# Start-up loads of the hybrid trunk kernel: activations split in four with their own semaphores, constants waited for later, first weight unit issued early, weight-load loops adjusted

A Trainium2 kernel in raw Bass, reviewed for correctness before it was run.

## The reference

~~~python
import jax
import jax.numpy as jnp
from jax import lax
import numpy as np
D_MODEL = 1024
BATCH = 1
SEQ = 512
DEPTH = 2
N_EVEN = (DEPTH + 1) // 2
N_ODD = DEPTH // 2
F32 = jnp.float32
NORM_EPS = 1e-6
D_FF = 2816
CONV_WIDTH = 4
LRU_WIDTH = D_MODEL // 2
LRU_BLOCKS = 8
LRU_BLOCK = LRU_WIDTH // LRU_BLOCKS
LRU_C = 8.0
RWKV_WIDTH = D_MODEL // 2
RWKV_HEADS = 8
RWKV_HEAD_DIM = RWKV_WIDTH // RWKV_HEADS
DECAY_RANK = 64
ICLR_RANK = 64
GATE_RANK = 128
RWKV_GN_EPS = 64e-5
SHIFT_WIDTH = 3 * RWKV_WIDTH + DECAY_RANK + ICLR_RANK + GATE_RANK
AB_IN = 2 * LRU_WIDTH + SHIFT_WIDTH
AB_MIX = LRU_WIDTH + RWKV_WIDTH
DN_HEADS = 8
DN_HEAD_DIM = 128
DN_WIDTH = DN_HEADS * DN_HEAD_DIM
DN_CHUNK = 64
C_IN = 4 * DN_WIDTH + 2 * DN_HEADS
kernel_name = 'hybrid_rglru_rwkv7_gdn_macaron'
def rmsnorm(x, w, eps=NORM_EPS):
    xf = x.astype(F32)
    y = xf * lax.rsqrt(jnp.mean(xf * xf, axis=-1, keepdims=True) + eps)
    return (y * w.astype(F32)).astype(x.dtype)
def swiglu(x, w_gate, w_up, w_down):
    return (jax.nn.silu(x @ w_gate) * (x @ w_up)) @ w_down
def causal_dwconv(x, w):
    k_w = w.shape[0]
    s = x.shape[1]
    xp = jnp.pad(x, ((0, 0), (k_w - 1, 0), (0, 0)))
    return sum(w[j] * xp[:, j:j + s] for j in range(k_w))
def token_shift(x):
    return jnp.pad(x[:, :-1], ((0, 0), (1, 0), (0, 0)))
def rg_lru(x, gate_a_w, gate_a_b, gate_x_w, gate_x_b, a_param):
    b, s, _ = x.shape
    xb = x.reshape(b, s, LRU_BLOCKS, LRU_BLOCK)
    r = jax.nn.sigmoid(jnp.einsum('bsgi,gij->bsgj', xb, gate_a_w).reshape(b, s, LRU_WIDTH) + gate_a_b)
    i = jax.nn.sigmoid(jnp.einsum('bsgi,gij->bsgj', xb, gate_x_w).reshape(b, s, LRU_WIDTH) + gate_x_b)
    log_a = -LRU_C * r.astype(F32) * jax.nn.softplus(-a_param.astype(F32))
    a = jnp.exp(log_a)
    u = jnp.sqrt(-jnp.expm1(2.0 * log_a)) * (i * x).astype(F32)
    def combine(c1, c2):
        a1, b1 = c1
        a2, b2 = c2
        return a1 * a2, a2 * b1 + b2
    _, h = lax.associative_scan(combine, (a, u), axis=1)
    return h.astype(x.dtype)
def rwkv7_time_mix(p, w0, w2, a0, a2, g2, k_k, k_a, r_k, ln_w, ln_b):
    b, s, _ = p.shape
    R = RWKV_WIDTH
    r = p[..., :R]
    k = p[..., R:2 * R]
    v = p[..., 2 * R:3 * R]
    o1 = 3 * R
    wl = p[..., o1:o1 + DECAY_RANK]
    al = p[..., o1 + DECAY_RANK:o1 + DECAY_RANK + ICLR_RANK]
    gl = p[..., o1 + DECAY_RANK + ICLR_RANK:]
    w_log = -jax.nn.softplus(-(w0 + jnp.tanh(wl) @ w2)) - 0.5
    decay = jnp.exp(-jnp.exp(w_log.astype(F32)))
    a = jax.nn.sigmoid(a0 + al @ a2)
    g = jax.nn.sigmoid(gl) @ g2
    def heads(t):
        return t.astype(F32).reshape(b, s, RWKV_HEADS, RWKV_HEAD_DIM)
    kk = heads(k * k_k)
    kk = kk / jnp.maximum(jnp.sqrt(jnp.sum(kk * kk, axis=-1, keepdims=True)), 1e-12)
    k_mod = k * (1.0 + (a - 1.0) * k_a)
    def time_major(t):
        return jnp.moveaxis(t, 1, 0)
    xs = (time_major(heads(r)), time_major(heads(decay)), time_major(heads(k_mod)),
          time_major(heads(v)), time_major(kk), time_major(heads(a)))
    def step(state, inp):
        r_t, w_t, k_t, v_t, kk_t, a_t = inp
        sa = jnp.einsum('bhvk,bhk->bhv', state, kk_t)
        state = (state * w_t[:, :, None, :]
                 - sa[..., None] * (kk_t * a_t)[:, :, None, :]
                 + v_t[..., None] * k_t[:, :, None, :])
        return state, jnp.einsum('bhvk,bhk->bhv', state, r_t)
    state0 = jnp.zeros((b, RWKV_HEADS, RWKV_HEAD_DIM, RWKV_HEAD_DIM), F32)
    _, y = lax.scan(step, state0, xs)
    y = jnp.moveaxis(y, 0, 1)
    mean = jnp.mean(y, axis=-1, keepdims=True)
    var = jnp.mean(jnp.square(y - mean), axis=-1, keepdims=True)
    yn = ((y - mean) * lax.rsqrt(var + RWKV_GN_EPS)).reshape(b, s, R) * ln_w + ln_b
    bonus = jnp.sum(heads(r) * heads(k_mod) * r_k.astype(F32), axis=-1, keepdims=True) * heads(v)
    return (yn + bonus.reshape(b, s, R)).astype(p.dtype) * g
def mixer_ab(h, w_in, conv_w, conv_b, ga_w, ga_b, gx_w, gx_b, a_param, mu,
             w0, w2, a0, a2, g2, k_k, k_a, r_k, ln_w, ln_b, w_out):
    z = h @ w_in
    L = LRU_WIDTH
    lru_x = z[..., :L]
    lru_gate = z[..., L:2 * L]
    shift_in = z[..., 2 * L:]
    xc = causal_dwconv(lru_x, conv_w) + conv_b
    y_a = rg_lru(xc, ga_w, ga_b, gx_w, gx_b, a_param) * jax.nn.gelu(lru_gate)
    p = shift_in + mu * (token_shift(shift_in) - shift_in)
    y_b = rwkv7_time_mix(p, w0, w2, a0, a2, g2, k_k, k_a, r_k, ln_w, ln_b)
    return jnp.concatenate([y_a, y_b], axis=-1) @ w_out
def gated_delta_rule_chunked(q, k, v, g, beta):
    b, s, nh, dk = q.shape
    dv = v.shape[-1]
    C = DN_CHUNK
    n = s // C
    def chunks(t):
        t = jnp.moveaxis(t.astype(F32), 2, 1)
        return t.reshape(t.shape[:2] + (n, C) + t.shape[3:])
    q, k, v, g, beta = chunks(q), chunks(k), chunks(v), chunks(g), chunks(beta)
    gc = jnp.cumsum(g, axis=-1)
    causal = jnp.tril(jnp.ones((C, C), bool))
    strict = jnp.tril(jnp.ones((C, C), bool), -1)
    decay = jnp.exp(jnp.where(causal, gc[..., :, None] - gc[..., None, :], -jnp.inf))
    kk = jnp.einsum('bhnid,bhnjd->bhnij', k, k)
    A = jnp.where(strict, beta[..., :, None] * kk * decay, 0.0)
    eye = jnp.eye(C, dtype=F32)
    rhs = jnp.concatenate([v * beta[..., None], k * (beta * jnp.exp(gc))[..., None]], axis=-1)
    sol = lax.linalg.triangular_solve(A + eye, rhs, left_side=True, lower=True, unit_diagonal=True)
    u = sol[..., :dv]
    w = sol[..., dv:]
    attn = jnp.einsum('bhnid,bhnjd->bhnij', q, k) * decay
    q_dec = q * jnp.exp(gc)[..., None]
    k_dec = k * jnp.exp(gc[..., -1:] - gc)[..., None]
    chunk_decay = jnp.exp(gc[..., -1])
    xs = tuple(jnp.moveaxis(t, 2, 0) for t in (u, w, q_dec, k_dec, attn, chunk_decay))
    def step(state, inp):
        u_c, w_c, qd_c, kd_c, at_c, cd_c = inp
        v_new = u_c - jnp.einsum('bhck,bhkv->bhcv', w_c, state)
        o = jnp.einsum('bhck,bhkv->bhcv', qd_c, state) + jnp.einsum('bhij,bhjv->bhiv', at_c, v_new)
        state = state * cd_c[..., None, None] + jnp.einsum('bhck,bhcv->bhkv', kd_c, v_new)
        return state, o
    _, o = lax.scan(step, jnp.zeros((b, nh, dk, dv), F32), xs)
    o = jnp.moveaxis(o, 0, 2).reshape(b, nh, s, dv)
    return jnp.moveaxis(o, 1, 2)
def l2norm(t, eps=1e-6):
    tf = t.astype(F32)
    return tf * lax.rsqrt(jnp.sum(tf * tf, axis=-1, keepdims=True) + eps)
def mixer_c(h, w_in, conv_w, A_log, dt_bias, norm_w, w_out):
    b, s, _ = h.shape
    W = DN_WIDTH
    z = h @ w_in
    qkv = jax.nn.silu(causal_dwconv(z[..., :3 * W], conv_w))
    gate = z[..., 3 * W:4 * W].reshape(b, s, DN_HEADS, DN_HEAD_DIM)
    beta = jax.nn.sigmoid(z[..., 4 * W:4 * W + DN_HEADS].astype(F32))
    alpha = z[..., 4 * W + DN_HEADS:].astype(F32)
    g = -jnp.exp(A_log.astype(F32)) * jax.nn.softplus(alpha + dt_bias.astype(F32))
    q = l2norm(qkv[..., :W].reshape(b, s, DN_HEADS, DN_HEAD_DIM)) * (DN_HEAD_DIM ** -0.5)
    k = l2norm(qkv[..., W:2 * W].reshape(b, s, DN_HEADS, DN_HEAD_DIM))
    v = qkv[..., 2 * W:].reshape(b, s, DN_HEADS, DN_HEAD_DIM)
    o = gated_delta_rule_chunked(q, k, v, g, beta)
    o = rmsnorm(o, norm_w) * jax.nn.silu(gate.astype(F32))
    return o.reshape(b, s, W).astype(h.dtype) @ w_out
def setup_inputs(seed: int = 0) -> dict:
    key = jax.random.key(seed)
    ks = iter(jax.random.split(key, 48))
    def nrm(shape, scale):
        return jax.random.normal(next(ks), shape, F32) * scale
    def unif(shape, lo, hi):
        return jax.random.uniform(next(ks), shape, F32, lo, hi)
    E, O, D = N_EVEN, N_ODD, D_MODEL
    a_pow = unif((E, LRU_WIDTH), 0.9, 0.999)
    a_base = a_pow ** (1.0 / LRU_C)
    dt = jnp.exp(unif((O, DN_HEADS), float(np.log(1e-3)), float(np.log(1e-1))))
    return {
        'x': nrm((BATCH, SEQ, D), 1.0),
        'ffn_norm': 1.0 + nrm((DEPTH, 2, D), 0.02),
        'ffn_w_gate': nrm((DEPTH, 2, D, D_FF), D ** -0.5),
        'ffn_w_up': nrm((DEPTH, 2, D, D_FF), D ** -0.5),
        'ffn_w_down': nrm((DEPTH, 2, D_FF, D), D_FF ** -0.5),
        'mix_norm': 1.0 + nrm((DEPTH, D), 0.02),
        'final_norm': 1.0 + nrm((D,), 0.02),
        'ab_w_in': nrm((E, D, AB_IN), D ** -0.5),
        'lru_conv_w': nrm((E, CONV_WIDTH, LRU_WIDTH), CONV_WIDTH ** -0.5),
        'lru_conv_b': nrm((E, LRU_WIDTH), 0.02),
        'lru_gate_a_w': nrm((E, LRU_BLOCKS, LRU_BLOCK, LRU_BLOCK), LRU_BLOCK ** -0.5),
        'lru_gate_a_b': nrm((E, LRU_WIDTH), 0.02),
        'lru_gate_x_w': nrm((E, LRU_BLOCKS, LRU_BLOCK, LRU_BLOCK), LRU_BLOCK ** -0.5),
        'lru_gate_x_b': nrm((E, LRU_WIDTH), 0.02),
        'lru_a_param': jnp.log(a_base) - jnp.log1p(-a_base),
        'rwkv_mu': unif((E, SHIFT_WIDTH), 0.0, 1.0),
        'rwkv_w0': unif((E, RWKV_WIDTH), -6.0, -1.0),
        'rwkv_w2': nrm((E, DECAY_RANK, RWKV_WIDTH), 0.1 * DECAY_RANK ** -0.5),
        'rwkv_a0': nrm((E, RWKV_WIDTH), 0.1),
        'rwkv_a2': nrm((E, ICLR_RANK, RWKV_WIDTH), ICLR_RANK ** -0.5),
        'rwkv_g2': nrm((E, GATE_RANK, RWKV_WIDTH), GATE_RANK ** -0.5),
        'rwkv_k_k': 0.85 + nrm((E, RWKV_WIDTH), 0.02),
        'rwkv_k_a': 1.0 + nrm((E, RWKV_WIDTH), 0.02),
        'rwkv_r_k': nrm((E, RWKV_HEADS, RWKV_HEAD_DIM), 0.1),
        'rwkv_ln_w': 1.0 + nrm((E, RWKV_WIDTH), 0.02),
        'rwkv_ln_b': nrm((E, RWKV_WIDTH), 0.02),
        'ab_w_out': nrm((E, AB_MIX, D), AB_MIX ** -0.5),
        'c_w_in': nrm((O, D, C_IN), D ** -0.5),
        'dn_conv_w': nrm((O, CONV_WIDTH, 3 * DN_WIDTH), CONV_WIDTH ** -0.5),
        'dn_A_log': jnp.log(unif((O, DN_HEADS), 1.0, 16.0)),
        'dn_dt_bias': dt + jnp.log(-jnp.expm1(-dt)),
        'dn_norm': 1.0 + nrm((O, DN_HEAD_DIM), 0.02),
        'c_w_out': nrm((O, DN_WIDTH, D), DN_WIDTH ** -0.5),
    }
def reference(x, ffn_norm, ffn_w_gate, ffn_w_up, ffn_w_down, mix_norm, final_norm,
              ab_w_in, lru_conv_w, lru_conv_b, lru_gate_a_w, lru_gate_a_b, lru_gate_x_w,
              lru_gate_x_b, lru_a_param, rwkv_mu, rwkv_w0, rwkv_w2, rwkv_a0, rwkv_a2,
              rwkv_g2, rwkv_k_k, rwkv_k_a, rwkv_r_k, rwkv_ln_w, rwkv_ln_b, ab_w_out,
              c_w_in, dn_conv_w, dn_A_log, dn_dt_bias, dn_norm, c_w_out):
    for l in range(DEPTH):
        i = l // 2
        x = x + 0.5 * swiglu(rmsnorm(x, ffn_norm[l, 0]), ffn_w_gate[l, 0], ffn_w_up[l, 0], ffn_w_down[l, 0])
        h = rmsnorm(x, mix_norm[l])
        if l % 2 == 0:
            x = x + mixer_ab(h, ab_w_in[i], lru_conv_w[i], lru_conv_b[i], lru_gate_a_w[i],
                             lru_gate_a_b[i], lru_gate_x_w[i], lru_gate_x_b[i], lru_a_param[i],
                             rwkv_mu[i], rwkv_w0[i], rwkv_w2[i], rwkv_a0[i], rwkv_a2[i],
                             rwkv_g2[i], rwkv_k_k[i], rwkv_k_a[i], rwkv_r_k[i], rwkv_ln_w[i],
                             rwkv_ln_b[i], ab_w_out[i])
        else:
            x = x + mixer_c(h, c_w_in[i], dn_conv_w[i], dn_A_log[i], dn_dt_bias[i], dn_norm[i], c_w_out[i])
        x = x + 0.5 * swiglu(rmsnorm(x, ffn_norm[l, 1]), ffn_w_gate[l, 1], ffn_w_up[l, 1], ffn_w_down[l, 1])
    return rmsnorm(x, final_norm)
_drawn_inputs = setup_inputs
def setup_inputs(seed=0):
    import zlib
    import numpy as np
    out = dict(_drawn_inputs(seed))
    spreads = {}
    factors = {'ffn_norm': 3.126,
     'final_norm': 8.993,
     'lru_gate_a_b': 64.0,
     'lru_gate_x_b': 64.0,
     'rwkv_w2': 8.0,
     'rwkv_a0': 3.888,
     'rwkv_k_k': 23.712,
     'rwkv_k_a': 6.165,
     'rwkv_ln_w': 17.071,
     'rwkv_ln_b': 18.062,
     'dn_norm': 33.212,
     'lru_conv_b': 3.229}
    for name, (base, spread) in spreads.items():
        noise = np.random.default_rng([zlib.crc32(name.encode()), seed]).standard_normal(out[name].shape)
        drawn = base * np.exp(spread * noise) if base else spread * noise
        out[name] = jnp.asarray(drawn.astype(out[name].dtype))
    for name, factor in factors.items():
        out[name] = (out[name] * factor).astype(out[name].dtype)
    return out
~~~

## The kernel before

This version passed the check below.

Parts that the change does not touch are left out, as marked.

~~~python
from contextlib import ExitStack, contextmanager
import concourse.bass as bass
import numpy as np
from concourse import mybir
ALU = mybir.AluOpType
ACT = mybir.ActivationFunctionType
F32 = mybir.dt.float32
F32R = mybir.dt.float32r
P = 128
SEQ = 512
D_MODEL = 1024
D_FF = 2816
KB = D_MODEL // P
FB = D_FF // P
HALF_FB = FB // 2
AB_BLOCKS = 22
C_BLOCKS = 32
AB_ORDER = [*range(8), 20, 21, *range(12, 20), *range(8, 12)]
CHUNK = 64
NCHUNK = SEQ // CHUNK
TT = SEQ // P
HEADS = 8
RING = 4
SPLIT = 2
UNIT = HALF_FB * P
EPS = 1e-6
DECAY_C = float(np.exp(-0.5))
PARAMS = {}
# ... lines 29 to 38 left out
NPARAM = sum(n for _, n in PARAMS.values())
CONSTS = ["ident", "ones", "ones_half", "upper", "strict", "pair1", "pair2", "pair4", "pair8", "pair16", "pair32"]
NCONST = len(CONSTS) * P + SEQ
# ... lines 42 to 97 left out
def hybrid_trunk_kernel(nc, x, params, const, w_gate, w_up, w_down, ab_in, ab_out, lru_a, lru_x,
                        rwkv_wa, rwkv_g, c_in, c_tail, c_out, out, plan=("ffn0", "ab", "ffn1", "ffn2", "c", "ffn3")):
    units, base = [], {}
    for phase in plan:
# ... lines 102 to 108 left out
        else:
            first, last, count = (ab_in, ab_out, AB_BLOCKS) if phase == "ab" else (c_in, c_out, C_BLOCKS)
            units += [(first[b], KB * P) for b in range(count)]
            units += [(last[m], KB * P) for m in range(KB)]
    n_units = len(units)
    norm_of = {phase: n for n, phase in enumerate(plan)}
    n_norms = len(plan) + 1
    norm_cols = []
    for phase in plan:
        if phase.startswith("ffn"):
            norm_cols.append(PARAMS["ffn_norm"][0] + int(phase[3]) * KB)
        else:
            norm_cols.append(PARAMS["mix_norm"][0] + (0 if phase == "ab" else KB))
    norm_cols.append(PARAMS["final_norm"][0])
    ffn_index = {phase: n for n, phase in enumerate(q for q in plan if q.startswith("ffn"))}
    with ExitStack() as ctx:
        arena_words = 53180
        ctx.enter_context(nc.sbuf_tensor("arena", [P, arena_words], F32))
# ... lines 127 to 131 left out
        Q = 4 * SEQ
        X_AT = 0
        H_AT = X_AT + KB * SEQ
        ACT_AT = H_AT + 2 * KB * SEQ
        RAW_AT = ACT_AT + 2 * FB * SEQ
        WS_AT = RAW_AT + RING * UNIT
        TMP_AT = WS_AT + 2 * SPLIT * UNIT
        RSTD_AT = TMP_AT + 4 * SEQ
        ACC_AT = RSTD_AT + SEQ
        CONST_AT = ACC_AT + SEQ
        PARAM_AT = CONST_AT + NCONST
        X = at("X", X_AT, [P, KB, SEQ])
        H = at("H", H_AT, [P, 2, KB, SEQ], F32R)
        H_PARTS = (H[:, 0], H[:, 1])
        HF = at("HF", H_AT, [P, KB, SEQ])
        A = at("A", ACT_AT, [P, 2, FB, SEQ], F32R)
        RAW = at("RAW", RAW_AT, [P, RING, UNIT])
        WS = at("WS", WS_AT, [P, 2, SPLIT, UNIT], F32R)
        GS = at("GS", TMP_AT, [P, 2, SEQ])
        US = at("US", TMP_AT + 2 * SEQ, [P, 2, SEQ])
        RSTD = at("RSTD", RSTD_AT, [P, SEQ])
        ACC = at("ACC", ACC_AT, [P, SEQ])
        CST = at("CST", CONST_AT, [P, NCONST])
        PRM = at("PRM", PARAM_AT, [P, NPARAM])
        def con(name):
            i = CONSTS.index(name) * P
            return CST[:, i:i + P]
        def par(name, i=0):
            c = PARAMS[name][0] + i
            return PRM[:, c:c + 1]
        BANK = [ctx.enter_context(nc.psum_tensor(f"bank{i}", [P, SEQ], F32)) for i in range(8)]
        GATE, UP, DOWN, SQ = BANK[0:2], BANK[2:4], BANK[4:6], BANK[6]
        def sem(name):
            return ctx.enter_context(nc.semaphore(name))
        landed = sem("params_landed")
        w_landed = [sem(f"weights_landed{s}") for s in range(RING)]
        hi_ready = sem("weights_hi_ready")
        lo_ready = sem("weights_lo_ready")
        unit_done = sem("unit_done")
        def pair_of(name):
            return [sem(f"{name}{b}") for b in range(2)]
        gs_ready, us_ready, silu_ready = pair_of("gs_ready"), pair_of("us_ready"), pair_of("silu_ready")
        prod_ready, ahi_ready, act_ready = pair_of("prod_ready"), pair_of("ahi_ready"), pair_of("act_ready")
        x_ready, sq_ready, acc_ready = pair_of("x_ready"), pair_of("sq_ready"), pair_of("acc_ready")
        hw_ready, hhi_ready, h_ready = pair_of("hw_ready"), pair_of("hhi_ready"), pair_of("h_ready")
        sum_ready, rms_ready, rstd_ready = sem("sum_ready"), sem("rms_ready"), sem("rstd_ready")
        acc_clear = sem("acc_clear")
        out_ready, stored = sem("out_ready"), sem("stored")
        vec_step, act_step = sem("vec_step"), sem("act_step")
        block = ctx.enter_context(nc.Block())
# ... lines 182 to 185 left out
        XC, GG = quad("XC", ACT_AT), quad("GG", ACT_AT + Q)
        RG, IG = quad("RG", ACT_AT + 2 * Q), quad("IG", ACT_AT + 3 * Q)
        LA, LU = quad("LA", ACT_AT + 4 * Q), quad("LU", ACT_AT + 5 * Q)
        SIG, AL = quad("SIG", ACT_AT), quad("AL", ACT_AT + 2 * Q)
        CUM, CPRE = quad("CUM", ACT_AT + 3 * Q), quad("CPRE", ACT_AT + 4 * Q)
        PINV = quad("PINV", ACT_AT + 5 * Q)
        LOW = at("LOW", ACT_AT + 7 * Q, [P, 2, SEQ])
        LW = at("LW", ACT_AT + 7 * Q + 2 * SEQ, [P, 2, 4, P])
        WA2 = at("WA2", ACT_AT + 6 * Q, [P, SEQ])
        KF, VF, RF = quad("KF", ACT_AT + 8 * Q), quad("VF", ACT_AT + 9 * Q), quad("RF", ACT_AT + 10 * Q)
        BV, T2, YI = quad("BV", H_AT + Q), quad("T2", H_AT + 2 * Q), quad("YI", H_AT + 3 * Q)
        KKSQ = quad("KKSQ", ACT_AT + 5 * Q)
        KH = quad("KH", H_AT + 3 * Q)
        KT, BT, VT, GT = (quad("KT", ACT_AT + 3 * Q), quad("BT", ACT_AT), quad("VT", ACT_AT + Q),
                          quad("GT", ACT_AT + 6 * Q))
        XTL, XTH = quad("XTL", ACT_AT + 5 * Q), quad("XTH", ACT_AT + 9 * Q)
        MBT = at("MBT", WS_AT, [P, HEADS, SEQ])
        SH = at("SH", ACT_AT + 2 * Q, [P, NCHUNK, 4, CHUNK])
        YF, DF = quad("YF", ACT_AT + 3 * Q), quad("DF", ACT_AT + 9 * Q)
        YA = quad("YA", H_AT)
        MIX_HI = at("MIX_HI", ACT_AT, [P, KB, SEQ], F32R)
        MIX_LO = at("MIX_LO", ACT_AT + 4 * Q, [P, KB, SEQ], F32R)
        INV = [{k: at(f"{k}{b}", RAW_AT + (5 * b + n) * SEQ, [P, TT, P]) for n, k in enumerate(("TT", "TM", "XX", "XT", "IU"))}
               for b in range(2)]
        TKM = [at(f"TKM{b}", TMP_AT + b * SEQ, [P, TT, P]) for b in range(2)]
        MKM = [at(f"MKM{b}", TMP_AT + (2 + b) * SEQ, [P, TT, P]) for b in range(2)]
        TMPQ = quad("TMPQ", TMP_AT)
        PAD = at("PAD", TMP_AT, [P, 2, 516])
        DIFF = at("DIFF", TMP_AT + 2 * 516, [P, SEQ])
        SPARE_AT = (PARAM_AT + NPARAM + 7) // 8 * 8
        G2 = at("G2", SPARE_AT, [P, SEQ])
        SMALL = at("SMALL", SPARE_AT + SEQ, [P, 16, 4])
        PEND = at("PEND", SPARE_AT + SEQ + 64, [P, 4, NCHUNK])
        SDEC = at("SDEC", SPARE_AT + SEQ + 96, [P, 4, CHUNK])
        LRU_SCALE = SMALL[:, 15, :]
        LRU_NSCALE = SMALL[:, 14, :]
# ... lines 222 to 232 left out
        x1_mm, x1_read, token_mm, token_read = pair_of("x1_mm"), pair_of("x1_read"), pair_of("token_mm"), pair_of("token_read")
        tm_ready, u_mm, iu_ready, xx_mm, xx_read = (pair_of("tm_ready"), pair_of("u_mm"), pair_of("iu_ready"),
                                                    pair_of("xx_mm"), pair_of("xx_read"))
        predict_mm, predict_added, solve_mm, solve_read, state_mm, state_ready = (sem("predict_mm"), sem("predict_added"), sem("solve_mm"), sem("solve_read"),
                                                    sem("state_mm"), sem("state_ready"))
# ... lines 238 to 240 left out
        pool_step = sem("pool_step")
        mixer_done = {"ab": sem("ab_core_done"), "c": sem("c_core_done")}
        def xt_of(h):
            return (XTL, XTH)[h // 4][:, h % 4, :].rearrange("p (t c) -> p t c", t=TT)
        QC, KC = at("QC", ACT_AT, [P, HEADS, SEQ]), at("KC", ACT_AT + 2 * Q, [P, HEADS, SEQ])
        VC, GC_ = at("VC", ACT_AT + 4 * Q, [P, HEADS, SEQ]), at("GATEC", ACT_AT + 6 * Q, [P, HEADS, SEQ])
        SQT = at("SQT", ACT_AT + 8 * Q, [P, 4, 2, SEQ])
        ATT = at("ATT", ACT_AT + 8 * Q, [P, HEADS, TT, P])
        DT, DS = at("DT", ACT_AT + 10 * Q, [P, 2, TT, P]), at("DS", ACT_AT + 10 * Q + 2 * SEQ, [P, 2, TT, P])
        KBETA, EROW = at("KBETA", TMP_AT, [P, 2, SEQ]), at("EROW", TMP_AT + 2 * SEQ, [P, 2, SEQ])
        XTC, KDT = at("XTC", H_AT, [P, HEADS, TT, P]), at("KDT", H_AT + 2 * Q, [P, HEADS, TT, P])
        VTK = at("VTK", WS_AT, [P, HEADS, TT, P])
        SC = at("SC", ACT_AT + 4 * Q, [P, 2, HEADS, P])
        CT = at("CT", SPARE_AT, [P, KB, 2 * HEADS])
        CTS = at("CTS", SPARE_AT + P, [P, 2, KB, 2 * HEADS], F32R)
        TL = at("TL", SPARE_AT + 3 * P, [P, 20, TT, HEADS])
        CD = at("CD", SPARE_AT + 3 * P + 640, [P, HEADS, NCHUNK])
        TF = at("TF", TMP_AT + 4 * SEQ - SEQ, [P, SEQ])
        BETA, GSUM, KDEC = TL[:, 0], TL[:, 1], TL[:, 2]
# ... lines 260 to 266 left out
        kq_mm, att_ready, qk_scaled = (pair_of(k) for k in ("kq_mm", "att_ready", "qk_scaled"))
        inv_base = {"ab": 0, "c": HEADS // 2 if "ab" in plan else 0}
        mat_base = 4 * inv_base["c"]
        used = {k: v if "ab" in plan else 0 for k, v in (
            ("conv_ready", 4), ("silu_done", 4), ("norm_sum_mm", 4), ("inv_norm_ready", 1), ("small_mm", 8), ("decay_ready", 1), ("predict_mm", 14), ("predict_added", 14), ("solve_mm", 8), ("solve_read", 8), ("state_mm", 7), ("state_ready", 7), ("out_mm", 4), ("out_read", 4), ("out_sq_mm", 4), ("out_sq_ready", 4), ("mixed_ready", 4), ("mixed_hi", 4), ("mixed_lo", 4), ("token_mm", 8), ("token_read", 8), ("pad_zero", 2), ("small_weights", 96), ("z_read", 22))}
        def tiles(ap):
            return ap.unsqueeze(1).to_broadcast([P, TT, P])
        def flat(t):
            return t[:, :, :].rearrange("p a b -> p (a b)")
        def last_use(eng, phase):
            if phase.startswith("ffn"):
                for j in range(2):
                    eng.wait_ge(us_ready[j], (ffn_index[phase] + 1) * (FB // 2))
            else:
                eng.wait_ge(z_read, AB_BLOCKS if phase == "ab" else used["z_read"] + C_BLOCKS)
        @block.sync
        def _(sp):
            def load(u, slot, src, cols):
                if fits(u - RING + 1):
                    sp.wait_ge(lo_ready, u - RING + 1)
                sp.dma_start(RAW[:, slot, 0:cols], src).then_inc(w_landed[slot], 16)
            sp.dma_start(X[:, :, :], x).then_inc(landed, 16)
            sp.dma_start(PRM[:, :], params).then_inc(landed, 16)
            sp.dma_start(CST[:, :], const).then_inc(landed, 16)
            for phase in plan:
                u0 = base[phase]
                if phase.startswith("ffn"):
                    n = int(phase[3])
                    for j in range(4):
                        load(u0 + j, (u0 + j) % RING, *units[u0 + j])
                    with sp.Fori(1, FB // 2) as i:
                        for j in range(4):
                            src = (w_gate, w_up)[j % 2][n, 2 * i + j // 2]
                            load(u0 + 4 * i + j, (u0 + j) % RING, src, KB * P)
                    u1 = u0 + 2 * FB
                    with sp.Fori(0, KB // 2) as i:
                        for j in range(4):
                            src = w_down[n, 2 * i + j // 2, :, (j % 2) * UNIT:(j % 2 + 1) * UNIT]
                            load(u1 + 4 * i + j, (u1 + j) % RING, src, UNIT)
                else:
                    count = AB_BLOCKS if phase == "ab" else C_BLOCKS
                    for j in range(count + KB):
                        if phase == "ab" and j == RING:
                            sp.wait_ge(unit_done, u0)
                            for half in range(2):
                                rows = slice(half * CHUNK, (half + 1) * CHUNK)
                                sp.wait_ge(pad_zero, 1)
                                for k, w in enumerate((lru_a, lru_x)):
                                    sp.dma_start(LW[rows, k, :, rows], w[half]).then_inc(small_weights, 16)
                            sp.dma_start(WA2[:, :], rwkv_wa).then_inc(small_weights, 16)
                            sp.dma_start(G2[:, :], rwkv_g).then_inc(small_weights, 16)
                        if phase == "c" and j == RING:
                            sp.wait_ge(unit_done, u0)
                            sp.dma_start(CT[:, :, :], c_tail).then_inc(small_weights, 16)
                        if j == count:
                            for s in range(2):
                                sp.wait_ge(xx_mm[s], 9 * (inv_base[phase] + HEADS // 2))
                        load(u0 + j, (u0 + j) % RING, *units[u0 + j])
            for m in range(KB):
                sp.wait_ge(out_ready, m + 1)
                sp.dma_start(out[m], HF[:, m, :]).then_inc(stored, 16)
            sp.wait_ge(stored, 16 * KB)
        @block.tensor
        def _(pe):
            def unit(bank, c, i, src, rows, first, last, norm=None, ready=None):
                s = c % SPLIT
                pe.wait_ge(lo_ready, c + 4 * i + 1)
                for j, r in enumerate(rows):
                    cols = slice(j * P, (j + 1) * P)
                    if norm is not None:
                        pe.wait_ge(h_ready[r % 2], KB // 2 * norm + r // 2 + 1)
                    if ready is not None:
                        ready(r)
                    pe.matmul(bank[:, :], WS[:, 0, s, cols], src[0][:, r, :], start=first and j == 0, stop=False)
                    pe.matmul(bank[:, :], WS[:, 0, s, cols], src[1][:, r, :], start=False, stop=False)
                    mm = pe.matmul(bank[:, :], WS[:, 1, s, cols], src[0][:, r, :],
                                   start=False, stop=last and j == len(rows) - 1)
                mm.then_inc(unit_done, 1)
            def norm_sum(n):
                pe.wait_ge(acc_ready[0], 4 * (n + 1))
                pe.wait_ge(acc_ready[1], 3 * (n + 1))
                pe.wait_ge(sq_ready[1], 4 * (n + 1))
                if n:
                    pe.wait_ge(rms_ready, n)
                pe.matmul(SQ[:, :], con("ones"), ACC[:, :], start=True, stop=False)
                pe.matmul(SQ[:, :], con("ones"), US[:, 1, :], start=False, stop=True).then_inc(sum_ready, 1)
            def ffn_up(phase, i, j, with_sum=False):
                q = ffn_index[phase] * (FB // 2)
                c = base[phase] + 2 * j
                if fits(q + i):
                    pe.wait_ge(gs_ready[j], q + i)
                unit(GATE[j], c, i, H_PARTS, range(KB), True, True, norm=norm_of[phase])
                if with_sum:
                    norm_sum(norm_of[phase])
                if fits(q + i):
# ... lines 362 to 374 left out
            def pe_inverse_level(q, l, masked, gy=0):
# ... lines 376 to 386 left out
                for s in range(2):
                    pe.wait_ge(iu_ready[s], 5 * q + l + 1)
                    if l == 0 and gy:
                        pe.wait_ge(token_read[s], gy)
                    if l < 4:
                        for j in range(TT):
                            mm = pe.matmul(BANK[4 * s][:, j * P:(j + 1) * P], INV[s]["XT"][:, j, :], INV[s]["IU"][:, j, :],
                                           start=True, stop=True)
                        mm.then_inc(xx_mm[s], 1)
                    for j in range(TT):
                        mm = pe.matmul(BANK[4 * s + 1][:, j * P:(j + 1) * P], INV[s]["IU"][:, j, :], INV[s]["XT"][:, j, :],
                                       start=True, stop=True)
                    mm.then_inc(xx_mm[s], 1)
            def mix_out(phase, ready):
                count = AB_BLOCKS if phase == "ab" else C_BLOCKS
                for m in range(KB):
                    pe.wait_ge(x_ready[m % 2], KB // 2 * (norm_of[phase] + 1) + m // 2)
                    unit(DOWN[m % 2], base[phase] + count + m, 0, (MIX_HI, MIX_LO), range(KB), True, True,
                         ready=ready if m == 0 else None)
            pe.wait_ge(landed, 48)
            for phase in plan:
                if phase.startswith("ffn"):
                    ffn_up(phase, 0, 0, with_sum=True)
                    ffn_up(phase, 0, 1)
                    with pe.Fori(1, FB // 2) as i:
                        for j in range(2):
                            ffn_up(phase, i, j)
                    for j in range(2):
                        pe.wait_ge(act_ready[j], (ffn_index[phase] + 1) * (FB // 2))
                    with pe.Fori(0, KB // 2) as i:
                        for j in range(2):
                            ffn_down(phase, i, j)
                if phase == "ab":
                    n, u0 = norm_of[phase], base[phase]
                    for t in range(AB_BLOCKS):
# ... lines 422 to 426 left out
                        if t in (8, 10):
                            k = (t - 8) // 2
                            pe.wait_ge(conv_ready, 4)
                            pe.wait_ge(small_weights, 16 * 6)
                            if k:
                                pe.wait_ge(gate_read, 4)
                            for b in range(4):
                                pe.matmul(BANK[2 + b][:, :], LW[:, k, b, :], XC[:, b, :],
                                          start=True, stop=True).then_inc(gate_mm, 1)
                        if t >= AB_BLOCKS - 2:
                            k = t - (AB_BLOCKS - 2)
                            rows = slice(k * CHUNK, (k + 1) * CHUNK)
                            pe.wait_ge(low_ready, 1)
                            for b in range(4):
                                pe.wait_ge(gate_read if k == 0 else low_read, 8 if k == 0 else b + 1)
                                pe.matmul(BANK[2 + b][:, :], WA2[rows, b * P:(b + 1) * P], LOW[rows, 0, :],
                                          start=True, stop=True).then_inc(small_mm, 1)
                    for b in range(4):
# ... lines 445 to 447 left out
                    for b in range(4):
                        pe.wait_ge(low_read, 5 + b)
                        pe.wait_ge(bon_in, b + 1)
                        pe.matmul(BANK[2 + b][:, :], con("ones_half"), T2[:, b, :], start=True, stop=True).then_inc(bon_mm, 1)
                    for k, (src, need) in enumerate(((VF, 0), (KH, 3), (PINV, 6))):
                        if need:
                            pe.wait_ge(fm_ready, need)
# ... lines 455 to 553 left out
                    for b in range(4):
                        pe.matmul(BANK[b][:, :], G2[:, b * P:(b + 1) * P], LOW[:, 1, :], start=True, stop=True).then_inc(g_mm, 1)
                    def branch_split(r):
                        if r < 4:
# ... lines 558 to 563 left out
                if phase == "c":
# ... lines 565 to 606 left out
                    pe.wait_ge(gtok_ready, 2)
                    def rows(h, q):
                        s = h % 2
                        if q > q0:
# ... lines 611 to 710 left out
        def _(act):
            def split_hi(c, i):
                cols = units[c][1]
                act.wait_ge(w_landed[c % RING], 16 * (c // RING + i + 1))
                if fits(c + 4 * i - SPLIT + 1):
                    act.wait_ge(unit_done, c + 4 * i - SPLIT + 1)
                act.activation(WS[:, 0, c % SPLIT, 0:cols], RAW[:, c % RING, 0:cols], ACT.Copy).then_inc(hi_ready, 1)
            def residual(n, i, j):
                act.wait_ge(x_ready[j], KB // 2 * n + i + 1)
                if j == 0 and fits(KB // 2 * n + i):
                    act.wait_ge(acc_ready[0], KB // 2 * n + i)
                if j == 1 and fits(3 * n + i):
                    act.wait_ge(acc_ready[1], 3 * n + i)
                    if n:
# ... lines 725 to 742 left out
            def act_inverse(q, finals):
# ... lines 744 to 746 left out
                                   ACT.Copy).then_inc(x1_read[s], 1)
                for l in range(5):
                    for s in range(2):
                        if l < 4:
                            act.wait_ge(xx_mm[s], 9 * q + 2 * l + 1)
                            act.activation(INV[s]["XX"][:, :, :], BANK[4 * s][:, :].rearrange("p (t c) -> p t c", t=TT),
                                           ACT.Copy).then_inc(xx_read[s], 1)
                        act.wait_ge(xx_mm[s], 9 * q + 2 * l + (2 if l < 4 else 1))
                        dst = INV[s]["XT"][:, :, :] if l < 4 else finals[s]
                        act.activation(dst, BANK[4 * s + 1][:, :].rearrange("p (t c) -> p t c", t=TT),
                                       ACT.Copy).then_inc(xx_read[s], 1)
            def act_gate(h):
                act.wait_ge(z_read, used["z_read"] + 24 + h + 1)
                act.activation(GC_[:, h, :], GC_[:, h, :], ACT.Silu).then_inc(gate_c, 1)
            step = Steps(act, act_step)
            act.wait_ge(landed, 48)
            split_hi(0, 0)
            split_hi(1, 0)
            for i in range(KB // 2):
                for j in range(2):
                    residual(0, i, j)
            for phase in plan:
                root(norm_of[phase])
                if phase.startswith("ffn"):
                    def up(i, j):
                        split_hi(base[phase] + 2 * j + 2, i)
                        ffn_act(phase, i, j)
                        split_hi(base[phase] + 2 * j + 3, i)
                        ffn_hi(phase, i, j)
                    def down(i, j):
                        for k in range(2):
                            split_next(base[phase] + 2 * FB + 2 * j + 2 + k, i)
                        residual(norm_of[phase] + 1, i, j)
                    def split_next(c, i):
                        if isinstance(i, int):
                            c, i = c + 4 * i, 0
                        if not isinstance(i, int) or c < n_units:
                            split_hi(c, i)
                    with act.Fori(0, FB // 2 - 1) as i:
                        for j in range(2):
# ... lines 787 to 789 left out
                    for j in range(2):
                        split_hi(up_last + 2 * j + 2, 0)
                        ffn_act(phase, i, j)
                        split_hi(up_last + 2 * j + 3, 0)
                        ffn_hi(phase, i, j)
                    with act.Fori(0, KB // 2 - 1) as i:
                        for j in range(2):
                            down(i, j)
                    for j in range(2):
                        down(KB // 2 - 1, j)
                if phase == "ab":
                    n, u0 = norm_of[phase], base[phase]
                    ap = PRM[:, PARAMS["lru_a_param"][0]:PARAMS["lru_a_param"][0] + 4]
                    step.link(act.activation(SMALL[:, 0, :], ap, ACT.Abs))
                    act.activation(SMALL[:, 1, :], SMALL[:, 0, :], ACT.Exp, scale=-1.0).then_inc(sp_act, 1)
                    act.wait_ge(sp_vec, 1)
                    act.activation(SMALL[:, 3, :], SMALL[:, 2, :], ACT.Ln).then_inc(sp_act, 1)
                    for t in range(AB_BLOCKS):
                        if t + 2 < AB_BLOCKS:
                            split_hi(u0 + t + 2, 0)
                        if 4 <= t < 8:
                            act.wait_ge(z_read, t + 1)
# ... lines 812 to 850 left out
                    act.activation(TMPQ[:, :, :], TMPQ[:, :, :], ACT.Exp, scale=-0.5,
                                   bias=float(10 * np.log(2.0))).then_inc(inv_norm_ready, 1)
                    act.wait_ge(unit_done, u0 + AB_BLOCKS)
                    for b in range(4):
                        act.activation(YA[:, b, :], GG[:, b, :], ACT.Copy).then_inc(ya_kept, 1)
# ... lines 856 to 861 left out
                    for p in range(HEADS // 2):
                        for s in range(2):
# ... lines 864 to 868 left out
                            rows = slice(s * CHUNK, (s + 1) * CHUNK)
                            act.activation(YI[rows, p, :], BANK[4 * s + 2][rows, :], ACT.Copy).then_inc(token_read[s], 1)
                        act_inverse(p, [xt_of(2 * p + s) for s in range(2)])
                    for c in range(NCHUNK):
# ... lines 873 to 890 left out
                if phase == "c":
                    n, u0, q0 = norm_of[phase], base[phase], inv_base[phase]
                    act.wait_ge(small_weights, used["small_weights"] + 16)
                    act.activation(CTS[:, 0, :, :], CT[:, :, :], ACT.Copy).then_inc(c_tail_hi, 1)
                    for t in range(-1, C_BLOCKS):
                        if t + 3 < C_BLOCKS:
# ... lines 897 to 917 left out
                        if t == 29:
# ... lines 919 to 921 left out
                            al = PARAMS["dn_A_log"][0]
                            act.activation(TL[:, 9, 0, :], PRM[:, al:al + HEADS], ACT.Exp).then_inc(al_act, 1)
                            act.wait_ge(al_vec, 1)
                            act.activation(TL[:, 8], TL[:, 7], ACT.Ln).then_inc(al_act, 1)
# ... lines 926 to 994 left out
        def _(pool):
# ... lines 996 to 1015 left out
            def pool_inverse(q, masked):
                for s in range(2):
                    w = INV[s]
                    pool.wait_ge(mat_ready[s], masked)
                    if q:
                        pool.wait_ge(u_mm[s], 5 * q)
                        pool.wait_ge(xx_mm[s], 9 * q)
                    step.link(pool.tensor_tensor(w["TM"][:, :, :], w["TT"][:, :, :], tiles(con("pair1")), ALU.mult))
                    pool.tensor_tensor(w["XT"][:, :, :], tiles(con("ident")), w["TM"][:, :, :],
# ... lines 1025 to 1050 left out
        def _(vec):
            def split_lo(c, i):
                cols = units[c][1]
                vec.wait_ge(hi_ready, c + 4 * i + 1)
                vec.tensor_tensor(WS[:, 1, c % SPLIT, 0:cols], RAW[:, c % RING, 0:cols],
                                  WS[:, 0, c % SPLIT, 0:cols].bitcast(F32), ALU.subtract).then_inc(lo_ready, 1)
            def split_next(c, i):
                if isinstance(i, int):
                    c, i = c + 4 * i, 0
                if not isinstance(i, int) or c < n_units:
                    split_lo(c, i)
            def residual_add(n, i, j, bank, factor, done):
                vec.wait_ge(unit_done, done)
                vec.scalar_tensor_tensor(X[:, 2 * i + j, :], bank[:, :], factor, X[:, 2 * i + j, :],
                                         ALU.mult, ALU.add).then_inc(x_ready[j], 1)
            def residual_split(n, i, j):
# ... lines 1067 to 1071 left out
                vec.tensor_scalar(GS[:, j, :], X[:, 2 * i + j, :],
                                  PRM[:, w:w + 1] if isinstance(i, int) else PRM[:, bass.ds(w, 1)],
                                  None, ALU.mult).then_inc(hw_ready[j], 1)
                vec.wait_ge(hhi_ready[j], q + 1)
# ... lines 1076 to 1080 left out
            def scaled(phase, i, j, k):
                q = ffn_index[phase] * (FB // 2) + i
                vec.wait_ge(unit_done, base[phase] + 4 * i + 2 * j + k + 1)
                if fits(q):
                    vec.wait_ge((prod_ready, act_ready)[k][j], q)
# ... lines 1086 to 1094 left out
                vec.wait_ge(ahi_ready[j], q + 1)
                vec.tensor_tensor(A[:, 1, 2 * i + j, :], US[:, j, :], A[:, 0, 2 * i + j, :].bitcast(F32),
                                  ALU.subtract).then_inc(act_ready[j], 1)
            def vec_inverse(q):
                for l in range(5):
                    for s in range(2):
                        vec.wait_ge(u_mm[s], 5 * q + l + 1)
                        vec.tensor_tensor(INV[s]["IU"][:, :, :], tiles(con("ident")),
                                          BANK[4 * s + 3][:, :].rearrange("p (t c) -> p t c", t=TT),
                                          ALU.subtract).then_inc(iu_ready[s], 1)
            def unit_vectors(h):
                for k, t in enumerate((QC, KC)):
                    vec.wait_ge(inv_norm_ready, used["inv_norm_ready"] + 2 * h + k + 1)
                    vec.tensor_tensor(t[:, h, :], t[:, h, :], SQT[:, h % 4, k, :], ALU.mult).then_inc(l2_done, 1)
            step = Steps(vec, vec_step)
            vec.wait_ge(landed, 48)
            split_lo(0, 0)
            split_lo(1, 0)
            for i in range(KB // 2):
                for j in range(2):
                    vec.sem_inc(x_ready[j], 1)
                    residual_split(0, i, j)
            for phase in plan:
                inverse_root(norm_of[phase])
                vec.wait_ge(rstd_ready, norm_of[phase] + 1)
                if phase.startswith("ffn"):
                    def up(i, j, c):
                        scaled(phase, i, j, 0)
                        split_lo(c + 2 * j + 2, 0 if isinstance(i, int) else i)
                        scaled(phase, i, j, 1)
                        product(phase, i, j)
                        split_lo(c + 2 * j + 3, 0 if isinstance(i, int) else i)
                        product_lo(phase, i, j)
                    def down(i, j):
                        c = base[phase] + 2 * FB + 2 * j
                        split_next(c + 2, i)
                        residual_add(norm_of[phase] + 1, i, j, DOWN[j], 0.5, c + 4 * i + 2)
                        split_next(c + 3, i)
# ... lines 1133 to 1146 left out
                if phase == "ab":
                    n, u0 = norm_of[phase], base[phase]
                    vec.wait_ge(unit_done, u0)
                    vec.memset(LW[:, :, :, :], 0.0).then_inc(pad_zero, 1)
                    vec.wait_ge(h_ready[1], KB // 2 * (n + 1))
                    vec.wait_ge(sum_ready, n + 1)
                    vec.memset(PAD[:, :, 0:3], 0.0).then_inc(pad_zero, 1)
                    S = [SMALL[:, k, :] for k in range(16)]
                    vec.wait_ge(sp_act, 1)
# ... lines 1156 to 1164 left out
                    step.link(vec.tensor_tensor(S[7], S[7], S[6], ALU.mult))
                    ap = PRM[:, PARAMS["lru_a_param"][0]:PARAMS["lru_a_param"][0] + 4]
                    step.link(vec.tensor_scalar(S[8], ap, -1.0, 0.0, ALU.mult, ALU.max))
                    step.link(vec.tensor_tensor(S[7], S[7], S[8], ALU.add))
                    step.link(vec.tensor_scalar(LRU_SCALE, S[7], 8.0, None, ALU.mult))
                    vec.tensor_scalar(LRU_NSCALE, S[7], -8.0, None, ALU.mult).then_inc(sp_vec, 1)
                    vec.wait_ge(pad_zero, 2)
                    for t in range(AB_BLOCKS):
                        pad = PAD[:, t % 2, :]
                        z = pad[:, 3:3 + SEQ]
                        step.wait()
                        if 4 <= t - 2 < 8:
                            vec.wait_ge(silu_done, t - 2 - 3)
                        vec.wait_ge(unit_done, u0 + t + 1)
                        vec.tensor_tensor(z, BANK[t % 2][:, :], RSTD[:, :], ALU.mult).then_inc(z_read, 1)
                        if t + 2 < AB_BLOCKS:
# ... lines 1181 to 1229 left out
                    vec.wait_ge(kk_raw, 4)
                    vec.wait_ge(unit_done, u0 + AB_BLOCKS)
                    for b in range(4):
                        vec.wait_ge(low_read, 5 + b)
# ... lines 1234 to 1327 left out
                if phase == "c":
                    n, u0, q0 = norm_of[phase], base[phase], inv_base[phase]
                    vec.wait_ge(h_ready[1], KB // 2 * (n + 1))
                    vec.wait_ge(sum_ready, n + 1)
                    vec.memset(PAD[:, :, 0:3], 0.0).then_inc(pad_zero, 1)
                    vec.wait_ge(pad_zero, used["pad_zero"] + 1)
                    vec.wait_ge(c_tail_hi, 1)
                    vec.tensor_tensor(CTS[:, 1, :, :], CT[:, :, :], CTS[:, 0, :, :].bitcast(F32), ALU.subtract).then_inc(c_tail_lo, 1)
                    def tail():
                        vec.wait_ge(small_mm, used["small_mm"] + 2)
# ... lines 1338 to 1361 left out
                    for t in range(C_BLOCKS):
                        step.wait()
                        vec.wait_ge(unit_done, u0 + t + 1)
                        if t < 24:
                            pad = PAD[:, t % 2, :]
# ... lines 1367 to 1487 left out
def kernel(**inputs):
# ... lines 1489 to 1494 left out
    args = [nc.dram_tensor(f"in_{k}", a.shape, _mybir.dt.from_np(a.dtype), kind="ExternalInput").ap()
            for k, a in arrays.items()]
    args.append(nc.dram_tensor("out_0_dram", (KB, P, SEQ), _mybir.dt.float32, kind="ExternalOutput").ap())
# ... lines 1498 to 1502 left out
~~~

## The change

The change shortens the start of the kernel. Instead of TensorE, ScalarE and VectorE waiting for all of `x`, the parameters and the constants, `x` arrives in four two-block pieces, each with its own semaphore, so the first norm's squares and splits begin on the first piece. The first weight unit is requested right behind that piece, and the first two weight splits are interleaved with the residual work. The constants land last and are waited for later; the weight loops skip the unit already loaded.

~~~diff
--- before.py
+++ after.py
@@ -162,9 +162,10 @@
         BANK = [ctx.enter_context(nc.psum_tensor(f"bank{i}", [P, SEQ], F32)) for i in range(8)]
         GATE, UP, DOWN, SQ = BANK[0:2], BANK[2:4], BANK[4:6], BANK[6]
         def sem(name):
             return ctx.enter_context(nc.semaphore(name))
-        landed = sem("params_landed")
+        landed = sem("constants_landed")
+        x_landed = [sem(f"x_landed{i}") for i in range(KB // 2)]
         w_landed = [sem(f"weights_landed{s}") for s in range(RING)]
         hi_ready = sem("weights_hi_ready")
         lo_ready = sem("weights_lo_ready")
         unit_done = sem("unit_done")
@@ -284,16 +285,19 @@
             def load(u, slot, src, cols):
                 if fits(u - RING + 1):
                     sp.wait_ge(lo_ready, u - RING + 1)
                 sp.dma_start(RAW[:, slot, 0:cols], src).then_inc(w_landed[slot], 16)
-            sp.dma_start(X[:, :, :], x).then_inc(landed, 16)
-            sp.dma_start(PRM[:, :], params).then_inc(landed, 16)
+            sp.dma_start(PRM[:, :], params).then_inc(x_landed[0], 16)
+            for i in range(KB // 2):
+                sp.dma_start(X[:, 2 * i:2 * i + 2, :], x[:, 2 * i:2 * i + 2, :]).then_inc(x_landed[i], 16)
+                if i == 0:
+                    load(0, 0, *units[0])
             sp.dma_start(CST[:, :], const).then_inc(landed, 16)
             for phase in plan:
                 u0 = base[phase]
                 if phase.startswith("ffn"):
                     n = int(phase[3])
-                    for j in range(4):
+                    for j in range(0 if u0 else 1, 4):
                         load(u0 + j, (u0 + j) % RING, *units[u0 + j])
                     with sp.Fori(1, FB // 2) as i:
                         for j in range(4):
                             src = (w_gate, w_up)[j % 2][n, 2 * i + j // 2]
@@ -304,24 +308,9 @@
                             src = w_down[n, 2 * i + j // 2, :, (j % 2) * UNIT:(j % 2 + 1) * UNIT]
                             load(u1 + 4 * i + j, (u1 + j) % RING, src, UNIT)
                 else:
                     count = AB_BLOCKS if phase == "ab" else C_BLOCKS
-                    for j in range(count + KB):
-                        if phase == "ab" and j == RING:
-                            sp.wait_ge(unit_done, u0)
-                            for half in range(2):
-                                rows = slice(half * CHUNK, (half + 1) * CHUNK)
-                                sp.wait_ge(pad_zero, 1)
-                                for k, w in enumerate((lru_a, lru_x)):
-                                    sp.dma_start(LW[rows, k, :, rows], w[half]).then_inc(small_weights, 16)
-                            sp.dma_start(WA2[:, :], rwkv_wa).then_inc(small_weights, 16)
-                            sp.dma_start(G2[:, :], rwkv_g).then_inc(small_weights, 16)
-                        if phase == "c" and j == RING:
-                            sp.wait_ge(unit_done, u0)
-                            sp.dma_start(CT[:, :, :], c_tail).then_inc(small_weights, 16)
-                        if j == count:
-                            for s in range(2):
-                                sp.wait_ge(xx_mm[s], 9 * (inv_base[phase] + HEADS // 2))
+                    for j in range(0 if u0 else 1, count + KB):
                         load(u0 + j, (u0 + j) % RING, *units[u0 + j])
             for m in range(KB):
                 sp.wait_ge(out_ready, m + 1)
                 sp.dma_start(out[m], HF[:, m, :]).then_inc(stored, 16)
@@ -342,8 +331,10 @@
                     mm = pe.matmul(bank[:, :], WS[:, 1, s, cols], src[0][:, r, :],
                                    start=False, stop=last and j == len(rows) - 1)
                 mm.then_inc(unit_done, 1)
             def norm_sum(n):
+                if n == 0:
+                    pe.wait_ge(landed, 16)
                 pe.wait_ge(acc_ready[0], 4 * (n + 1))
                 pe.wait_ge(acc_ready[1], 3 * (n + 1))
                 pe.wait_ge(sq_ready[1], 4 * (n + 1))
                 if n:
@@ -402,9 +393,8 @@
                 for m in range(KB):
                     pe.wait_ge(x_ready[m % 2], KB // 2 * (norm_of[phase] + 1) + m // 2)
                     unit(DOWN[m % 2], base[phase] + count + m, 0, (MIX_HI, MIX_LO), range(KB), True, True,
                          ready=ready if m == 0 else None)
-            pe.wait_ge(landed, 48)
             for phase in plan:
                 if phase.startswith("ffn"):
                     ffn_up(phase, 0, 0, with_sum=True)
                     ffn_up(phase, 0, 1)
@@ -758,12 +748,14 @@
             def act_gate(h):
                 act.wait_ge(z_read, used["z_read"] + 24 + h + 1)
                 act.activation(GC_[:, h, :], GC_[:, h, :], ACT.Silu).then_inc(gate_c, 1)
             step = Steps(act, act_step)
-            act.wait_ge(landed, 48)
-            split_hi(0, 0)
-            split_hi(1, 0)
+            act.wait_ge(x_landed[0], 32)
             for i in range(KB // 2):
+                if i == 1:
+                    split_hi(0, 0)
+                if i == 3:
+                    split_hi(1, 0)
                 for j in range(2):
                     residual(0, i, j)
             for phase in plan:
                 root(norm_of[phase])
@@ -1106,15 +1098,18 @@
                 for k, t in enumerate((QC, KC)):
                     vec.wait_ge(inv_norm_ready, used["inv_norm_ready"] + 2 * h + k + 1)
                     vec.tensor_tensor(t[:, h, :], t[:, h, :], SQT[:, h % 4, k, :], ALU.mult).then_inc(l2_done, 1)
             step = Steps(vec, vec_step)
-            vec.wait_ge(landed, 48)
-            split_lo(0, 0)
-            split_lo(1, 0)
             for i in range(KB // 2):
+                vec.wait_ge(x_landed[i], 32 if i == 0 else 16)
+                if i == 1:
+                    split_lo(0, 0)
+                if i == 3:
+                    split_lo(1, 0)
                 for j in range(2):
                     vec.sem_inc(x_ready[j], 1)
                     residual_split(0, i, j)
+            vec.wait_ge(landed, 16)
             for phase in plan:
                 inverse_root(norm_of[phase])
                 vec.wait_ge(rstd_ready, norm_of[phase] + 1)
                 if phase.startswith("ffn"):
~~~

## The check

The check is the build for the chip, then a run in the instruction-level simulator with its race detector on. The run must end, and the outputs must be finite and agree with the reference within bounds. The ways it can end:

A. it passes
B. a data race: two accesses to the same memory (SBUF, PSUM or DRAM) that nothing orders, a PSUM bank conflict among them
C. a semaphore race: a wait that different increments can meet, or an increment or clear that is not ordered with a wait and can change what the wait sees
D. deadlock or hang: instructions wait on each other for ever, whether the build finds the cycle, the simulator stops, or the run times out
E. NaN or inf turns up in an output or on the way
F. wrong values: finite, but they differ from the reference by more than the check allows
G. a read of memory that was never written or still holds another tile's data, or an access out of bounds
H. the build refuses the kernel: no space, an operand or instruction that the hardware rules do not allow, or a check of the builder such as low-precision accumulation
I. the chip stops the program with an error

## The review, before the run

**Early loads.** `x_landed[0]` collects two DMAs, `params` and the first piece of X. Both VectorE and ScalarE wait for 32, the full sum, so no partial mixture can satisfy the wait. The Trainium skill's DMA page warns about semaphores shared by DMAs in flight, and waiting for the total avoids that. `x_landed[1..3]` get 16 each and are waited for at 16. Safe.

**ScalarE reads of X.** ScalarE waits directly only for `x_landed[0]`. Its `residual(0, i, j)` waits `x_ready[j] >= i + 1`. VectorE raises that with `vec.sem_inc(x_ready[j], 1)` after `vec.wait_ge(x_landed[i], ...)`. The order is transitive. Safe.

**CST.** TensorE's first visible use is `con("ones")` in `norm_sum(0)`, now behind `pe.wait_ge(landed, 16)`. VectorE waits `landed` before the phases. GpSimd uses come after signals from those engines. Part of the GpSimd setup is not shown; a leftover wait there for 48 would also stall.

**Interleaved splits.** ScalarE issues `split_hi(0, 0)` after `residual(0, 0, *)`. VectorE's `split_lo(0, 0)` sits at the same point and needs `hi_ready >= 1`. The `i == 3` pair matches too. Neither split needs `unit_done` for c = 0 or 1. There is no cycle here.

**Unit 0.** It is loaded once early. `range(0 if u0 else 1, 4)` skips it only in the phase with base 0. `w_landed[0]` still counts one DMA per use of the slot. Safe.

**Mixer weight loop: the least trusted place.** The old loop did more than call `load`. At `j == RING` it sent LW (four DMAs), WA2 and G2, each with `.then_inc(small_weights, 16)`, which is 96 in total. In phase "c" it sent CT for another 16. At `j == count` it waited for `xx_mm` to reach `9 * (inv_base[phase] + HEADS // 2)`. The new body is only `load(u0 + j, (u0 + j) % RING, *units[u0 + j])`. No added line in the diff issues these DMAs elsewhere. The table entry `("small_weights", 96)` shows that the six removed DMAs were the whole supply in "ab".

The consumers are unchanged. In "ab", at t = 8, TensorE executes `pe.wait_ge(small_weights, 16 * 6)`. The semaphore stays at 0, so TensorE never issues the gate matmuls or later units. ScalarE has a further wait for `used["small_weights"] + 16`, which is 112, in phase "c".

**Does something else fail first?** Dropping the `xx_mm` wait would let output-projection weights land in RAW while INV, aliased at `RAW_AT`, is in use. That needs loads to reach unit u0 + 22.

With TensorE stopped at t = 8, `unit_done` is at most u0 + 9. `split_hi` for unit c needs `unit_done >= c - 1`, so the last split is u0 + 10 and `lo_ready` is at most u0 + 11. A load of u needs `lo_ready >= u - 3`, so loads stop by u0 + 14. The inverse never starts, so that overlap is never reached.

LW, WA2 and G2 are never read without their data either, because the wait comes before the matmuls. The ffn0 phase before "ab" keeps its old ring and waits.

**What follows the stall.** VectorE waits for more `unit_done`, ScalarE for `unit_done` and reads, and sync for `lo_ready`. Nothing outside can raise `small_weights`, so the run cannot end. The default plan contains both "ab" and "c".

**Shapes and numerics.** `x[:, 2 * i:2 * i + 2, :]` matches the X slice, and the four pieces cover all eight blocks. The arithmetic is unchanged.

Chances: A 2%, B 2%, C 1%, D 92%, E 0.5%, F 1%, G 1%, H 0.5%, I 0%.

Forecast: D

## The result

The version deadlocked.

~~~text
DeadlockException: Deadlock detected!
simulate(): machine quiescent with 41 timeline(s) still parked — deadlock:
  core 0 I-12161: parked on DeviceAcquire { device: Engine { engine: Activation, component: WAIT_STAGE }, role: OTHER, parts: DeviceParts { mask: 65535, mode: 0 } }
  core 0 I-1348: parked on DeviceAcquire { device: Engine { engine: PE, component: WAIT_STAGE }, role: OTHER, parts: DeviceParts { mask: 65535, mode: 0 } }
  core 0 I-1348: parked on SemWait { wait: SyncWait { sync_type: semaphore, id: 145, ant_name: Some("small_weights"), wait_mode: sem_ge_imm, wait_value: Some(96), wait_reg: None }, receive_overhead_ns: 29 }
  core 0 I-1349: parked on DeviceAcquire { device: Engine { engine: PE, component: WAIT_STAGE }, role: OTHER, parts: DeviceParts { mask: 65535, mode: 0 } }
  core 0 I-1350: parked on DeviceAcquire { device: Engine { engine: PE, component: WAIT_STAGE }, role: OTHER, parts: DeviceParts { mask: 65535, mode: 0 } }
  core 0 I-1351: parked on DeviceAcquire { device: Engine { engine: PE, component: WAIT_STAGE }, role: OTHER, parts: DeviceParts { mask: 65535, mode: 0 } }
  core 0 I-1353: parked on DeviceAcquire { device: Engine { engine: PE, component: WAIT_STAGE }, role: OTHER, parts: DeviceParts { mask: 65535, mode: 0 } }
  core 0 I-260: parked on SemWait { wait: SyncWait { sync_type: semaphore, id: 110, ant_name: Some("weights_lo_ready"), wait_mode: sem_ge_imm, wait_value: Some(72), wait_reg: None }, receive_overhead_ns: 0 }
  core 0 I-7160: parked on SemWait { wait: SyncWait { sync_type: semaphore, id: 111, ant_name: Some("unit_done"), wait_mode: sem_ge_imm, wait_value: Some(70), wait_reg: None }, receive_overhead_ns: 8 }
  core 0 I-7162: parked on DeviceAcquire { device: Engine { engine: Activation, component: WAIT_STAGE }, role: OTHER, parts: DeviceParts { mask: 65535, mode: 0 } }
  core 0 I-7164: parked on DeviceAcquire { device: Engine { engine: Activation, component: WAIT_STAGE }, role: OTHER, parts: DeviceParts { mask: 65535, mode: 0 } }
  core 0 I-7166: parked on DeviceAcquire { device: Engine { engine: Activation, component: WAIT_STAGE }, role: OTHER, parts: DeviceParts { mask: 65535, mode: 0 } }
  core 0 I-7168: parked on DeviceAcquire { device: Engine { engine: Activation, component: WAIT_STAGE }, role: OTHER, parts: DeviceParts { mask: 65535, mode: 0 } }
  core 0 I-7170: parked on DeviceAcquire { device: Engine { engine: Activation, component: WAIT_STAGE }, role: OTHER, parts: DeviceParts { mask: 65535, mode: 0 } }
[cut]
~~~

## The repair

A later version passed the same check. Against the failing version:

~~~diff
--- before.py
+++ after.py
@@ -304,18 +304,33 @@
                             load(u0 + 4 * i + j, (u0 + j) % RING, src, KB * P)
                     u1 = u0 + 2 * FB
                     with sp.Fori(0, KB // 2) as i:
                         for j in range(4):
                             src = w_down[n, 2 * i + j // 2, :, (j % 2) * UNIT:(j % 2 + 1) * UNIT]
                             load(u1 + 4 * i + j, (u1 + j) % RING, src, UNIT)
                 else:
                     count = AB_BLOCKS if phase == "ab" else C_BLOCKS
                     for j in range(0 if u0 else 1, count + KB):
+                        if phase == "ab" and j == RING:
+                            sp.wait_ge(unit_done, u0)
+                            for half in range(2):
+                                rows = slice(half * CHUNK, (half + 1) * CHUNK)
+                                sp.wait_ge(pad_zero, 1)
+                                for k, w in enumerate((lru_a, lru_x)):
+                                    sp.dma_start(LW[rows, k, :, rows], w[half]).then_inc(small_weights, 16)
+                            sp.dma_start(WA2[:, :], rwkv_wa).then_inc(small_weights, 16)
+                            sp.dma_start(G2[:, :], rwkv_g).then_inc(small_weights, 16)
+                        if phase == "c" and j == RING:
+                            sp.wait_ge(unit_done, u0)
+                            sp.dma_start(CT[:, :, :], c_tail).then_inc(small_weights, 16)
+                        if j == count:
+                            for s in range(2):
+                                sp.wait_ge(xx_mm[s], 9 * (inv_base[phase] + HEADS // 2))
                         load(u0 + j, (u0 + j) % RING, *units[u0 + j])
             for m in range(KB):
                 sp.wait_ge(out_ready, m + 1)
                 sp.dma_start(out[m], HF[:, m, :]).then_inc(stored, 16)
             sp.wait_ge(stored, 16 * KB)
         @block.tensor
         def _(pe):
             def unit(bank, c, i, src, rows, first, last, norm=None, ready=None):
                 s = c % SPLIT
~~~

## Why

**The fault.** The rewritten mixer branch of the sync engine's loop changed more than its range. The old body of `for j in range(count + KB):` held three blocks ahead of `load`; the new body is only `load(u0 + j, (u0 + j) % RING, *units[u0 + j])`. The block at `phase == "ab" and j == RING` issued four LW DMAs, one WA2 and one G2, each `.then_inc(small_weights, 16)`. That is the 96 recorded in `("small_weights", 96)`. No printed line issues them anywhere else, while the consumer stays: `pe.wait_ge(small_weights, 16 * 6)`.

**Order of events.** An ffn phase has 2 * 22 = 44 gate and up units and 4 * 4 = 16 down units. With ffn0 first, the "ab" phase starts at u0 = 60.

At t = 8 TensorE reaches the wait for 96. In sync's program order the increments used to stand at j = 4, before the load of unit 64. Sync runs past that point and issues nothing for `small_weights`. So this is not a cycle at its root: the semaphore has no producer left. The message shows it: `ant_name: Some("small_weights")`, `wait_value: Some(96)`.

The other semaphore waits in the printed part of the message follow:

- Sync loads unit u after `lo_ready >= u - 3`. The parked `weights_lo_ready` wait for 72 is the load of unit 75, j = 15. TensorE also waits on that semaphore in `unit`, but it stands at the earlier `small_weights` wait.
- Having passed the load of unit 74, sync saw `lo_ready` at 71, so unit 70 was split. `split_hi(70)` needs `unit_done >= 69`.
- The parked `unit_done` wait for 70 says it never got further. So nine "ab" units, t = 0 to 8, were done when TensorE stopped.
- Unit 71 cannot be split until `unit_done` reaches 70. That needs the unit of t = 9, which TensorE issues only after the `small_weights` wait.

In the printed code two waits have the value 70: ScalarE's `split_hi(71)` and VectorE's `vec.wait_ge(unit_done, u0 + t + 1)` at t = 9. The printed line does not name its engine. The Activation entries with neighbouring numbers suggest ScalarE, and the list is cut.

**The repair.** It puts the three blocks back inside the new range. The `j == RING` block for "ab" cures this deadlock: the six DMAs raise `small_weights` to 96 and deliver the data that the gate matmuls and later ones read. It does not merely silence the check. Its waits on `unit_done` and `pad_zero` keep the DMAs behind the previous phase's matmuls and behind the memset of LW.

The CT block serves phase "c", which this run did not reach. Without it ScalarE's wait for `used["small_weights"] + 16` = 112 would have starved in the same way (not run).

The `xx_mm` wait at `j == count` has nothing to do with this deadlock. It keeps the output-projection weights, unit 82 onward, out of RAW until the inverse matmuls that use INV, at the same `RAW_AT`, have been counted. Restoring the DMAs without it would probably expose an overwrite there (not run).

The split X loads, the early unit 0, the later `landed` waits and the moved splits all remain in the passing version, so they did not cause the failure.

## On a chip

Yes: the wait for 96 has no producer in the program, so TensorE would stop for good and the execute would time out. This rests on the code and on the Trainium skill's page "Debugging Trainium Hangs", which lists unsatisfiable semaphore waits as a cause of hangs.

## The review in hindsight

The forecast was right, and so was its cause. The deciding step was to read the deleted lines of the mixer loop as producers and count them: "96 in total", against the unchanged `pe.wait_ge(small_weights, 16 * 6)`.

The bounds that it used to rule out an earlier overwrite of INV also came out exactly. `unit_done` at most u0 + 9 = 69, `lo_ready` at most u0 + 11 = 71 and loads ending at u0 + 14 = 74 match the parked waits for 70 and 72.

One point was left open, a possible wait for 48 in unprinted GpSimd lines. The repaired version passes without any change there, which closes it. There is no real flaw to name.

## What to carry to other kernels

When a loop header or body is rewritten, go through each deleted line and ask which semaphore it raised and which wait it held. For every semaphore whose increments were removed, sum what is left and compare it with each remaining wait. Here six deleted DMAs took away all 96 that one TensorE wait needed, and the other semaphore waits in the printed part of the message were downstream of that. In a deadlock report, look first for the wait whose semaphore no remaining instruction raises.
